# A change to a kernel

A Trainium2 kernel in raw Bass. Each change is traced through the code before it is run; then its result is given, and at the end why.

## The inputs

From the reference program:

~~~python
D_MODEL = 1024
BATCH = 1
SEQ = 512
DEPTH = 2
N_HEADS = 16
HEAD_DIM = D_MODEL // N_HEADS
D_FF = -(-8 * D_MODEL // (3 * 256)) * 256
N_A_LAYERS = DEPTH // 2
N_B_LAYERS = DEPTH - N_A_LAYERS
BLOCK = 128
ROPE_THETA = 10000.0
NORM_EPS = 1e-6
DILATED_BRANCHES = ((128, 1), (512, 4), (2048, 16))
DEPTH_2 = 1
CHUNK = 64
D_SHORT = D_MODEL
D_CONF = D_MODEL
SHORT_K = 3
CONF_K = 31
D_FF_2 = -(-8 * D_MODEL // (3 * 256)) * 256
N_MOD = 6
EPS = 1e-6
LN_EPS = 1e-5
SPLITS = (D_SHORT, 2 * D_SHORT, 3 * D_SHORT,
          3 * D_SHORT + D_CONF, 3 * D_SHORT + 2 * D_CONF,
          3 * D_SHORT + 2 * D_CONF + D_MODEL)
D_IN = 3 * D_SHORT + 2 * D_CONF + 2 * D_MODEL
_drawn_inputs = setup_inputs
def setup_inputs(seed=0):
    out = dict(first_inputs(seed))
    for name, value in second_inputs(seed + 1).items():
        if name != "x":
            out[name + "_2"] = value
    return out
def setup_inputs(seed=0):
    import zlib
    import numpy as np
    out = dict(_drawn_inputs(seed))
    spreads = {}
    factors = {'norm_mix': 3.285,
     'norm_kv': 8.0,
     'norm_ffn': 2.92,
     'norm_final': 2.728,
     'norm_mix_g_2': 3.016,
     'conv_conf_b_2': 27.103,
     'conf_ln_g_2': 51.937,
     'conf_ln_b_2': 183.037,
     'norm_ffn_g_2': 3.701}
    for name, (base, spread) in spreads.items():
        noise = np.random.default_rng([zlib.crc32(name.encode()), seed]).standard_normal(out[name].shape)
        drawn = base * np.exp(spread * noise) if base else spread * noise
        out[name] = __import__('jax').numpy.asarray(drawn.astype(out[name].dtype))
    for name, factor in factors.items():
        out[name] = (out[name] * factor).astype(out[name].dtype)
    return out
~~~

## The kernel

This version passes the check below. Parts that the changes do not touch are left out, as marked.

~~~python
from contextlib import ExitStack
import numpy as np
import concourse.bass as bass
from concourse import mybir
F32 = mybir.dt.float32
F32R = mybir.dt.float32r
BF16 = mybir.dt.bfloat16
ALU = mybir.AluOpType
ACT = mybir.ActivationFunctionType
P = 128
SEQ = 512
D = 1024
KD = D // P
HEADS = 16
HD = 64
# ... lines 16 to 18 left out
PARTS = (8, 8, 6)
# ... lines 20 to 23 left out
BLK = 128
NB = SEQ // BLK
NEG = -1e30
U_QKV = (0, 50)
U_WO = (12, 62)
U_FFN = (16, 66, 140)
U_CONF, U_SHORT, U_GA, U_GB, U_CO, U_OUT = 100, 108, 120, 128, 132, 136
# ... lines 31 to 40 stand in the diff
    0, 8, 16, 24, 32, 40, 48, 56, 64, 72, 80, 88, 96, 104)
V_SW = V_ADA + 48
V_CW = V_SW + KD * SHORT_K
V_ALL = V_CW + KD * CONF_K
# ... lines 45 to 56 left out
    half = HD // 2
# ... lines 58 to 80 left out
def wait_apart(eng, sem, value, passed):
    eng.wait_ge(sem, value)
    if not isinstance(value, int):
        eng.sem_inc(passed, 1)
def loop(eng, lo, hi, body, peel=False):
# ... lines 86 to 90 left out
def build_program(nc, x_t, const_d, vec_d, stream, ada_w, out_t):
    with ExitStack() as ctx:
        def sb(name, shape, dt=F32, stack=ctx):
            return stack.enter_context(nc.sbuf_tensor(name, shape, dt))
        def sem(name):
            return ctx.enter_context(nc.semaphore(name))
        h = sb("h", [P, KD, SEQ])
        xh, xl = sb("xh", [P, KD, SEQ], F32R), sb("xl", [P, KD, SEQ], F32R)
# ... lines 99 to 102 left out
        con = sb("con", [P, C_ALL])
        vec = sb("vec", [P, V_ALL])
        ntri, nones = sb("ntri", [P, P], F32R), sb("nones", [P, P], F32R)
        idb, maskb = sb("idb", [P, P], BF16), sb("maskb", [P, P], BF16)
        rstd = sb("rstd", [P, SEQ])
        ssum = sb("ssum", [P, SEQ])
        sq = [sb(f"sq{s}", [P, SEQ]) for s in range(2)]
# ... lines 110 to 133 stand in the diff
            aprod = sb("aprod", [P, KD, P], F32, r)
            asum = [sb(f"asum{s}", [P, P], F32, r) for s in range(2)]
        PADC = CONF_K - 1
        PADS = SHORT_K - 1
        cin = sb("cin", [P, KD, PADC + SEQ])
        acc = sb("acc", [P, KD, SEQ])
# ... lines 140 to 149 stand in the diff
        w_hi, w_lo = sem("w_hi"), sem("w_lo")
        used = sem("used")
        evac = [sem("evac0"), sem("evac1")]
        consts = sem("consts")
        cs_ready = sem("cs_ready")
        ss_clear = sem("ss_clear")
        sq_ready, sq_added = sem("sq_ready"), sem("sq_added")
# ... lines 157 to 163 left out
        x_hi, x_lo = sem("x_hi"), sem("x_lo")
        x2_hi, x2_lo = sem("x2_hi"), sem("x2_lo")
        z_done, z_abs, z_exp, z_ln = sem("z_done"), sem("z_abs"), sem("z_exp"), sem("z_ln")
        sp_ready, sp_hi, sp_lo, cum = sem("sp_ready"), sem("sp_hi"), sem("sp_lo"), sem("cum")
        w_exp = sem("w_exp")
        pv_done = sem("pv_done")
        qk_hi, qk_lo = sem("qk_hi"), sem("qk_lo")
        v_tr, v_nat = sem("v_tr"), sem("v_nat")
        perm, rot = sem("perm"), sem("rot")
# ... lines 173 to 179 stand in the diff
        ada_fold, ada_sum, ada_mm = sem("ada_fold"), sem("ada_sum"), sem("ada_mm")
        modc_ready, gmc_ready, y_ready = sem("modc_ready"), sem("gmc_ready"), sem("y_ready")
        padded = sem("padded")
# ... lines 183 to 189 left out
        passed = sem("passed")
        block = ctx.enter_context(nc.Block())
        def f32(ap):
            return ap.bitcast(F32)
# ... lines 194 to 197 left out
        ident = con[:, C_ID:C_ID + P]
        ones = con[:, C_ONE:C_ONE + P]
        ssum2 = con[:, C_COUNT:C_COUNT + SEQ]
        Q_IN, Q_FFN0, Q_MID, Q_FFN1, Q_FIN, Q_VAR, Q_FFN2, Q_OUT = range(8)
        S_IN, S_FFN0, S_MID, S_FFN1, S_FIN, S_MIX2, S_MEAN, S_VAR, S_FFN2, S_OUT = range(10)
# ... lines 203 to 249 left out
        def _(eng):
# ... lines 251 to 261 left out
            def residual(u0, rnd, gains=None, gains2=None, gains_sq=None, last=False):
                def pair(u):
                    for s in range(2):
# ... lines 265 to 274 left out
                        if gains_sq is not None:
                            wait_apart(eng, sq2_added, n + 1, passed)
                            eng.activation(tmp[s][:, :], tile(h, n), ACT.Square,
                                           scale=col(vec, gains_sq + n)).then_inc(sq2_ready, 1)
# ... lines 279 to 282 left out
            def attention(layer):
                base = PAIRS * layer
                def slot(i, par, gemm=True, attn=True):
                    p = 2 * i + par
                    a, gp = p - 1, p + base
                    def step(j):
                        g = 3 * par + j
                        return U_QKV[layer] + 3 * i + g // 2, g % 2
                    def split(j):
# ... lines 292 to 376 stand in the diff
                    slot(i + 1, 0)
                slot(PAIRS // 2 - 1, 1)
                slot(PAIRS // 2, 0, gemm=False)
            def ffn(which, hid, last):
                u, f = U_FFN[which], FT * which
                for part, nt in enumerate(PARTS):
# ... lines 383 to 439 left out
                    def step(j):
                        g = 3 * par + j
                        return U_SHORT + 3 * i + g // 2, g % 2
# ... lines 443 to 495 left out
        def _(eng):
            def split_lo(u, s):
                if isinstance(u, int) and u >= U_END:
                    return
                eng.wait_ge(w_hi, 2 * u + s + 1)
                eng.tensor_tensor(wl[s][:, :, :], raw[s][:, :, :], f32(wh[s][:, :, :]), ALU.subtract).then_inc(w_lo, 1)
# ... lines 502 to 525 left out
            def statistic(idx, eps, between=None):
                r = idx - (idx > S_MEAN)
                eng.wait_ge(stat, idx + 1)
                eng.tensor_scalar(var4[:, :], O[:, 0:NB], 1.0 / D, eps, ALU.mult, ALU.add).then_inc(var_ready, 1)
                eng.wait_ge(root_ready, r + 1)
                eng.tensor_tensor(tmp[0][:, :].rearrange("p (b t) -> p b t", b=NB),
                                  ident.unsqueeze(1).to_broadcast([P, NB, P]),
                                  root4[:, :].unsqueeze(2).to_broadcast([P, NB, P]), ALU.mult).then_inc(diag_ready, 1)
                if between is not None:
                    split_lo(*between)
                eng.wait_ge(spread, r + 1)
                eng.tensor_copy(rstd[:, :], O[:, :]).then_inc(rstd_ready, 1)
            def attention(layer):
                base = PAIRS * layer
                def slot(i, par, gemm=True, attn=True):
                    p = 2 * i + par
                    a, gp = p - 1, p + base
# ... lines 543 to 549 stand in the diff
                            wait(eng, qk_lo, 2 * gp)
                        else:
                            wait(eng, v_tr, gp)
                        if j == 0:
                            eng.scalar_tensor_tensor(qkv[j][:, :], G[s][:, :], HD ** -0.5, rstd[:, :], ALU.mult,
# ... lines 555 to 639 stand in the diff
                    slot(i + 1, 0)
                slot(PAIRS // 2 - 1, 1)
                slot(PAIRS // 2, 0, gemm=False)
            def ffn(which, last):
                u, f = U_FFN[which], FT * which
                for part, nt in enumerate(PARTS):
                    def hidden(v):
                        n = v - u
                        if which < 2:
                            eng.wait_ge(used, 2 * v + 1)
                            wait(eng, silu, n + f)
                            eng.tensor_tensor(gs[:, :], G[0][:, :], rstd[:, :], ALU.mult).then_inc(evac[0], 1)
# ... lines 652 to 696 left out
            def conv_end(t):
# ... lines 698 to 701 left out
                eng.scalar_tensor_tensor(tile(acc, t), tile(acc, t), col(vec, V_CB + t), tmp[0][:, :], ALU.add,
                                         ALU.add).then_inc(u_ready, 1)
# ... lines 704 to 707 left out
            eng.wait_ge(in_con, 16)
            for dst, c in ((ntri, C_NTRI), (nones, C_NONE), (idb, C_ID), (maskb, C_MASK)):
                eng.tensor_copy(dst[:, :], con[:, c:c + P]).then_inc(consts, 1)
            statistic(S_IN, EPS)
            eng.wait_ge(rstd_ready, 1)
            attention(0)
            residual(U_WO[0], x_before=KD, gains=V_FFN0)
# ... lines 715 to 720 stand in the diff
            residual(U_WO[1], x_before=3 * KD, gains=V_FFN1)
# ... lines 722 to 730 stand in the diff
            def diagonal():
                eng.tensor_tensor(tmp[0][:, :].rearrange("p (b t) -> p b t", b=NB),
                                  ident.unsqueeze(1).to_broadcast([P, NB, P]),
                                  root4[:, :].unsqueeze(2).to_broadcast([P, NB, P]), ALU.mult).then_inc(diag_ready, 1)
            def output(n):
                eng.scalar_tensor_tensor(h[:, n, :], h[:, n, :], vec[:, V_FIN + n:V_FIN + n + 1], rstd[:, :],
                                         ALU.mult, ALU.mult).then_inc(y_ready, 1)
            eng.wait_ge(stat, S_MIX2 + 1)
            eng.tensor_scalar(var4[:, :], O[:, 0:NB], 1.0 / D, EPS, ALU.mult, ALU.add).then_inc(var_ready, 1)
            eng.tensor_scalar(mean4[:, :], O[:, NB:2 * NB], 1.0 / D, None, ALU.mult).then_inc(sum2_ready, 1)
# ... lines 741 to 783 left out
                    def step(j):
                        g = 3 * par + j
                        return U_SHORT + 3 * i + g // 2, g % 2
# ... lines 787 to 887 left out
        def _(eng):
# ... lines 889 to 895 left out
            def add_round(rnd, second=False):
                with eng.Fori(0, KD // 2) as i:
                    for s in range(2):
                        add_square(s, 2 * i + s + 8 * rnd)
                        if second:
                            eng.wait_ge(sq2_ready, 2 * i + s + 1)
                            eng.wait_ge(sq2_added, 2 * i + s + 2)
                            eng.tensor_tensor(ssum2, ssum2, tmp[s][:, :], ALU.add).then_inc(sq2_added, 1)
            def inverse_root(idx, cleared):
                eng.wait_ge(var_ready, idx + 1)
                eng.tensor_tensor(root4[:, :], var4[:, :], mhalf[:, 0:1].to_broadcast([P, NB]), ALU.pow)\
                   .then_inc(root_ready, 1)
                clear(cleared)
            def attention(layer):
                base = PAIRS * layer
                def slot(i, par, gemm=True, attn=True):
                    p = 2 * i + par
# ... lines 913 to 919 stand in the diff
                        eng.tensor_tensor(qkv[j][:, :], qkv[j][:, :], con[:, C_COS:C_COS + SEQ],
                                          ALU.mult).then_inc(roped_c, 1)
                        eng.wait_ge(roped_c, 2 * p + j + 1)
                        eng.tensor_tensor(qkv[j][:, :], qkv[j][:, :], tmp[j][:, :], ALU.add).then_inc(roped, 1)
                    if layer == 0:
                        if gemm:
                            lo(qh, ql, 0)
# ... lines 927 to 1036 left out
        def _(eng):
# ... lines 1038 to 1052 left out
            def both(u, src_h, src_l, ready, before):
                for k in range(KD):
                    for s in range(2):
                        product(u, s, src_h, src_l, ready, before, ks=[k])
            def statistic(ready, count, total=ssum, at=0):
                eng.wait_ge(ready, count)
                for b in range(NB):
                    mm = eng.matmul(O[:, at + b:at + b + 1], total[:, BLK * b:BLK * b + BLK], ones[:, 0:1], start=True, stop=True)
                mm.then_inc(stat, 1)
            def spread_root(idx):
                eng.wait_ge(diag_ready, idx - (idx > S_MEAN) + 1)
                eng.matmul(O[:, :], ones, tmp[0][:, :], start=True, stop=True).then_inc(spread, 1)
            def attention(layer):
                base = PAIRS * layer
                x_before = 2 * KD * layer
                def slot(i, par, gemm=True, attn=True):
                    p = 2 * i + par
                    a, gp, ap = p - 1, p + base, 1 - par
                    def step(j):
                        g = 3 * par + j
                        return U_QKV[layer] + 3 * i + g // 2, g % 2
                    def project(lo, hi):
                        if not gemm:
                            for m in range(lo * 14 // 24, hi * 14 // 24):
                                product(U_WO[layer], m // 7, yh, yl, o_lo, base, ks=[m % 7])
                            return
                        for j in range(3):
                            ks = range(max(lo - 8 * j, 0), min(hi - 8 * j, 8))
                            u, s = step(j)
                            if len(ks) == 0:
                                continue
                            if layer == 1 and j > 0:
# ... lines 1085 to 1232 stand in the diff
                    slot(i + 1, 0)
                slot(PAIRS // 2 - 1, 1)
                slot(PAIRS // 2, 0, gemm=False)
            def modulation(j, s):
                eng.wait_ge(ada_sum, j + 1)
                eng.matmul(col(M, j), asum[s][:, :], ones[:, 0:1], start=True, stop=True).then_inc(ada_mm, 1)
# ... lines 1239 to 1315 left out
    g, u, at = tiles(gate), tiles(up), 0
# ... lines 1317 to 1330 left out
    turn = lambda *ts: np.stack(ts, 1).reshape(-1, P, KD, P)
# ... lines 1332 to 1364 left out
~~~

## The check

Each version is built for the chip and then run in the instruction-level simulator with its race detector on. The run must end, and the outputs must be finite and agree with the reference within bounds. A version can fail by a data race, a semaphore race, a deadlock, NaN or inf, wrong values, a read of memory that it has not written, or a refusal by the build. The simulator fills memory that was never written with NaN and refuses most reads of bytes that still belong to an earlier tile.

## Change 1, to the kernel above

~~~diff
--- before.py
+++ after.py
@@ -31,10 +31,14 @@
 ADA_TILES = PARTS[0] + KD + PARTS[1]
 assert ADA_TILES * 2 == 48
 U_END = U_FFN[2] + (2 * FT + len(PARTS) * KD) // 2
-CHUNKS = ((0, 384), (384, 768), (768, 1280))
-OFF_K = {3: 0, 2: 128, 1: 384, 0: 768}
 OFF_Q = {0: 0, 1: 128, 2: 384, 3: 768}
 TRI = 1280
+BANKS = 5
+TURNS = ((2, 1), (1, 3), (3, 2), (0, 0))
+def key_strip(hh, b):
+    return {0: (3 + hh, 0), 1: (1 - hh, 0), 2: (2, 256 * hh), 3: (1 - hh, 384)}[b]
+def query_strip(hh, b):
+    return key_strip(hh, NB - 1 - b)
 C_ID, C_ONE, C_NTRI, C_NONE, C_MASK, C_PERM, C_COS, C_SIN, C_COUNT = 0, 128, 256, 384, 512, 640, 768, 1280, 1792
 C_ALL = C_COUNT + TRI
 V_MIX0, V_MIX1, V_KV, V_FFN0, V_FFN1, V_FIN, V_MIX2, V_CB, V_LG, V_LB, V_FFN2, V_FIN2, V_C, V_ADA = (
@@ -110,24 +114,21 @@
         tmp = [sb(f"tmp{s}", [P, SEQ]) for s in range(2)]
         modc = sb("modc", [P, 48])
         cs = sb("cs", [P, KD])
-        small = sb("small", [P, 16])
+        small = sb("small", [P, 32])
         var4, root4 = sb("var4", [P, NB]), sb("root4", [P, NB])
         mean4 = sb("mean4", [P, NB])
         gmc = sb("gmc", [P, 16])
         mhalf = sb("mhalf", [P, 1])
         with ExitStack() as r:
-            sph, spl, wa = sb("sph", [P, TRI], F32R, r), sb("spl", [P, TRI], F32R, r), sb("wa", [P, TRI], F32, r)
+            sph, spl = [sb(n, [P, BANKS, SEQ], F32R, r) for n in ("sph", "spl")]
         with ExitStack() as r:
             ma, sgb = sb("ma", [P, KD, SEQ], F32, r), sb("sgb", [P, KD, SEQ], F32, r)
         x2h, x2l = sb("x2h", [P, KD, SEQ], F32R), sb("x2l", [P, KD, SEQ], F32R)
         with ExitStack() as r:
-            qh = [sb(f"qh{i}", [P, SEQ], F32R, r) for i in range(2)]
-            ql = [sb(f"ql{i}", [P, SEQ], F32R, r) for i in range(2)]
-            kh = [sb(f"kh{i}", [P, SEQ], F32R, r) for i in range(2)]
-            kl = [sb(f"kl{i}", [P, SEQ], F32R, r) for i in range(2)]
+            qh, ql, kh, kl = [sb(n, [P, SEQ], F32R, r) for n in ("qh", "ql", "kh", "kl")]
             qkv = [sb(f"qkv{i}", [P, SEQ], F32, r) for i in range(3)]
-            vn = [sb(f"vn{i}", [P, NB, P], F32, r) for i in range(2)]
-            ez, sp = sb("ez", [P, TRI], F32, r), sb("sp", [P, TRI], F32, r)
+            vn = sb("vn", [P, NB, P], F32, r)
+            ez, sp = [sb(n, [P, BANKS, SEQ], F32, r) for n in ("ez", "sp")]
         with ExitStack() as r:
             gs, us, si, af = [sb(n, [P, SEQ], F32, r) for n in ("gs", "us", "si", "af")]
             araw = [sb(f"araw{s}", [P, KD, P], F32, r) for s in range(2)]
@@ -140,10 +141,9 @@
         csb, sgt = sb("csb", [P, SEQ]), sb("sgt", [P, SEQ])
         cv = sb("cv", [P, PADS + SEQ])
         G = [ctx.enter_context(nc.psum_tensor(f"G{s}", [P, SEQ], F32)) for s in range(2)]
-        Z = [ctx.enter_context(nc.psum_tensor(f"Z{s}", [P, SEQ], F32)) for s in range(3)]
+        Z = [ctx.enter_context(nc.psum_tensor(f"Z{s}", [P, SEQ], F32)) for s in range(BANKS)]
         O = ctx.enter_context(nc.psum_tensor("O", [P, SEQ], F32))
-        T = ctx.enter_context(nc.psum_tensor("T", [P, SEQ], F32))
-        M = ctx.enter_context(nc.psum_tensor("M", [P, SEQ], F32))
+        M = Z[BANKS - 1]
         in_vec, in_con = sem("in_vec"), sem("in_con")
         in_h = [sem(f"in_h{n}") for n in range(KD)]
         landed = [sem("landed0"), sem("landed1")]
@@ -173,7 +173,7 @@
         roped_c, roped = sem("roped_c"), sem("roped")
         o_hi, o_lo = sem("o_hi"), sem("o_lo")
         zmax, zneg, p_exp, rden = sem("zmax"), sem("zneg"), sem("p_exp"), sem("rden")
-        den_diag, p_tr = sem("den_diag"), sem("p_tr")
+        p_norm, p_tr = sem("p_norm"), sem("p_tr")
         p_cp_a, p_cp_d = sem("p_cp_a"), sem("p_cp_d")
         silu, a_raw, a_hi, a_lo = sem("silu"), sem("a_raw"), sem("a_hi"), sem("a_lo")
         ada_land = [sem("ada_land0"), sem("ada_land1")]
@@ -292,85 +292,82 @@
                         if gemm:
                             u, s = step(j)
                             split_hi(u + 1, s)
-                    def scores_a(hh):
-                        n = 3 * (2 * a + hh)
-                        for c, (lo, hi) in enumerate(CHUNKS):
+                    def scores_a(chunks):
+                        n = BANKS * a
+                        for c in chunks:
                             eng.wait_ge(z_done, n + c + 1)
-                            eng.activation(ez[:, lo:hi], Z[c][:, 0:hi - lo], ACT.Abs).then_inc(z_abs, 1)
-                        for c, (lo, hi) in enumerate(CHUNKS):
+                            eng.activation(ez[:, c, :], Z[c][:, :], ACT.Abs).then_inc(z_abs, 1)
+                        for c in chunks:
                             eng.wait_ge(z_abs, n + c + 1)
-                            eng.activation(ez[:, lo:hi], ez[:, lo:hi], ACT.Exp, scale=-1.0).then_inc(z_exp, 1)
-                        for c, (lo, hi) in enumerate(CHUNKS):
+                            eng.activation(ez[:, c, :], ez[:, c, :], ACT.Exp, scale=-1.0).then_inc(z_exp, 1)
+                        for c in chunks:
                             eng.wait_ge(z_exp, n + c + 1)
-                            eng.activation(ez[:, lo:hi], ez[:, lo:hi], ACT.Ln, bias=1.0).then_inc(z_ln, 1)
-                    def weights_a(hh):
-                        n = 3 * (2 * a + hh)
-                        for c, (lo, hi) in enumerate(CHUNKS):
-                            eng.wait_ge(cum, n + c + 1)
-                            eng.activation(wa[:, lo:hi], Z[c][:, 0:hi - lo], ACT.Exp).then_inc(w_exp, 1)
+                            eng.activation(ez[:, c, :], ez[:, c, :], ACT.Ln, bias=1.0).then_inc(z_ln, 1)
+                    def weights_a(chunks):
+                        for c in chunks:
+                            eng.wait_ge(cum, BANKS * a + c + 1)
+                            eng.activation(ez[:, c, :], Z[c][:, :], ACT.Exp).then_inc(w_exp, 1)
                     def exp_b(hh):
                         eng.wait_ge(zneg, 2 * a + hh + 1)
                         for b in range(NB):
-                            o, w = OFF_Q[b], BLK * (b + 1)
-                            eng.activation(ez[:, o:o + w], sp[:, o:o + w], ACT.Exp, bias=small[:, 4 + b:5 + b],
-                                           accum_out=small[:, 8 + b:9 + b]).then_inc(p_exp, 1)
-                    def copy_b(hh):
-                        for c in (0, 2):
-                            lo, hi = CHUNKS[c]
-                            eng.wait_ge(p_tr, 3 * (2 * a + hh) + c + 1)
-                            eng.activation(sp[:, lo:hi], Z[c][:, 0:hi - lo], ACT.Copy).then_inc(p_cp_a, 1)
+                            c, o = query_strip(hh, b)
+                            w = BLK * (b + 1)
+                            at = 16 * hh + b
+                            eng.activation(ez[:, c, o:o + w], sp[:, c, o:o + w], ACT.Exp, bias=small[:, at + 4:at + 5],
+                                           accum_out=small[:, at + 8:at + 9]).then_inc(p_exp, 1)
+                    def copy_b(c, turn):
+                        eng.wait_ge(p_tr, BANKS * a + turn)
+                        eng.activation(sp[:, c, :], Z[c][:, :], ACT.Copy).then_inc(p_cp_a, 1)
                     def copy_hi(dst, j):
                         if layer == 0:
                             u, s = step(j)
                             eng.wait_ge(evac[s], u + 1)
                         else:
                             eng.wait_ge(roped, 2 * p + j + 1)
-                        eng.activation(dst[par][:, :], qkv[j][:, :], ACT.Copy).then_inc(qk_hi, 1)
+                        eng.activation(dst[:, :], qkv[j][:, :], ACT.Copy).then_inc(qk_hi, 1)
                     def values():
                         eng.wait_ge(v_tr, gp)
-                        eng.activation(vn[1 - par][:, :, :].rearrange("p b d -> p (b d)"), T[:, :],
-                                       ACT.Copy).then_inc(v_nat, 1)
+                        eng.activation(vn[:, :, :].rearrange("p b d -> p (b d)"), O[:, :], ACT.Copy).then_inc(v_nat, 1)
                     def out_hi():
-                        wait_apart(eng, pv_done, 2 * gp, passed)
+                        wait_apart(eng, pv_done, gp, passed)
                         eng.activation(tile(yh, a), O[:, :], ACT.Copy).then_inc(o_hi, 1)
                     if layer == 0:
                         if attn:
-                            scores_a(0)
+                            scores_a((0, 1, 2))
+                            values()
+                            scores_a((3, 4))
                         split(0)
                         if attn:
-                            weights_a(0)
-                            values()
+                            weights_a((0, 1, 2))
                         if gemm:
                             copy_hi(qh, 0)
                         if attn:
-                            scores_a(1)
+                            weights_a((3, 4))
                         split(1)
-                        if gemm:
-                            copy_hi(kh, 1)
-                        if attn:
-                            weights_a(1)
-                        split(2)
-                        if attn:
-                            out_hi()
-                    else:
-                        if attn:
-                            exp_b(0)
-                            values()
-                        split(0)
-                        if attn:
-                            copy_b(0)
-                        if gemm:
-                            copy_hi(qh, 0)
-                        if attn:
-                            exp_b(1)
-                        split(1)
-                        if attn:
-                            copy_b(1)
-                        split(2)
                         if gemm:
                             copy_hi(kh, 1)
                         if attn:
                             out_hi()
+                        split(2)
+                    else:
+                        if attn:
+                            values()
+                            exp_b(0)
+                        split(0)
+                        if attn:
+                            exp_b(1)
+                            copy_b(1, 1)
+                        if gemm:
+                            copy_hi(qh, 0)
+                        if attn:
+                            copy_b(2, 3)
+                            copy_b(4, 5)
+                        split(1)
+                        if attn:
+                            out_hi()
+                        if gemm:
+                            copy_hi(kh, 1)
+                        split(2)
                 slot(0, 0, attn=False)
                 with eng.Fori(0, PAIRS // 2 - 1) as i:
                     slot(i, 1)
@@ -543,7 +540,10 @@
                     def step(j):
                         g = 3 * par + j
                         return U_QKV[layer] + 3 * i + g // 2, g % 2
-                    def project(j):
+                    def split_step(j):
+                        u, s = step(j)
+                        split_lo(u + 1, s)
+                    def project(j, split=True):
                         u, s = step(j)
                         eng.wait_ge(used, 2 * u + s + 1)
                         if j < 2:
@@ -555,85 +555,89 @@
                                                      ALU.mult).then_inc(evac[s], 1)
                         else:
                             eng.tensor_tensor(qkv[j][:, :], G[s][:, :], rstd[:, :], ALU.mult).then_inc(evac[s], 1)
-                        split_lo(u + 1, s)
-                    def scores_a(hh):
-                        n = 3 * (2 * a + hh)
-                        for chunks in ((0, 1), (2,)):
-                            for c in chunks:
-                                lo, hi = CHUNKS[c]
-                                eng.wait_ge(z_ln, n + c + 1)
-                                eng.scalar_tensor_tensor(sp[:, lo:hi], Z[c][:, 0:hi - lo], 0.0, ez[:, lo:hi], ALU.max,
-                                                         ALU.add).then_inc(sp_ready, 1)
-                            for c in chunks:
-                                lo, hi = CHUNKS[c]
-                                eng.wait_ge(sp_ready, n + c + 1)
-                                eng.tensor_copy(sph[:, lo:hi], sp[:, lo:hi]).then_inc(sp_hi, 1)
-                            for c in chunks:
-                                lo, hi = CHUNKS[c]
-                                eng.wait_ge(sp_hi, n + c + 1)
-                                eng.tensor_tensor(spl[:, lo:hi], sp[:, lo:hi], f32(sph[:, lo:hi]),
-                                                  ALU.subtract).then_inc(sp_lo, 1)
+                        if split:
+                            split_step(j)
+                    def scores_a(chunks):
+                        n = BANKS * a
+                        for c in chunks:
+                            eng.wait_ge(z_ln, n + c + 1)
+                            eng.scalar_tensor_tensor(sp[:, c, :], Z[c][:, :], 0.0, ez[:, c, :], ALU.max,
+                                                     ALU.add).then_inc(sp_ready, 1)
+                        for c in chunks:
+                            eng.wait_ge(sp_ready, n + c + 1)
+                            eng.tensor_copy(sph[:, c, :], sp[:, c, :]).then_inc(sp_hi, 1)
+                        for c in chunks:
+                            eng.wait_ge(sp_hi, n + c + 1)
+                            eng.tensor_tensor(spl[:, c, :], sp[:, c, :], f32(sph[:, c, :]),
+                                              ALU.subtract).then_inc(sp_lo, 1)
                     def maxima_b(hh):
                         n = 2 * a + hh
                         for b in range(NB):
-                            o, w = OFF_Q[b], BLK * (b + 1)
-                            c = (0, 0, 1, 2)[b]
-                            z0 = o - CHUNKS[c][0]
-                            wait_apart(eng, z_done, 3 * (2 * (gp - 1) + hh) + c + 1, passed)
-                            eng.tensor_tensor_reduce(sp[:, o:o + w], Z[c][:, z0:z0 + w],
-                                                     con[:, C_COUNT + o:C_COUNT + o + w], 1.0, -3e38, ALU.add,
-                                                     ALU.max, small[:, b:b + 1]).then_inc(zmax, 1)
+                            c, o = query_strip(hh, b)
+                            w, at = BLK * (b + 1), C_COUNT + OFF_Q[b]
+                            wait_apart(eng, z_done, BANKS * (gp - 1) + c + 1, passed)
+                            eng.tensor_tensor_reduce(sp[:, c, o:o + w], Z[c][:, o:o + w], con[:, at:at + w], 1.0, -3e38,
+                                                     ALU.add, ALU.max, small[:, 16 * hh + b:16 * hh + b + 1])\
+                               .then_inc(zmax, 1)
                         eng.wait_ge(zmax, NB * n + NB)
-                        eng.tensor_scalar(small[:, 4:8], small[:, 0:4], -1.0, None, ALU.mult).then_inc(zneg, 1)
-                    def inverse_b(hh):
+                        eng.tensor_scalar(small[:, 16 * hh + 4:16 * hh + 8], small[:, 16 * hh:16 * hh + 4], -1.0, None,
+                                          ALU.mult).then_inc(zneg, 1)
+                    def normalise_b(hh):
                         n = 2 * a + hh
                         eng.wait_ge(p_exp, NB * n + NB)
-                        eng.reciprocal(small[:, 12:16], small[:, 8:12]).then_inc(rden, 1)
+                        eng.reciprocal(small[:, 16 * hh + 12:16 * hh + 16], small[:, 16 * hh + 8:16 * hh + 12])\
+                           .then_inc(rden, 1)
                         eng.wait_ge(rden, n + 1)
-                        eng.tensor_tensor(sq[hh][:, :].rearrange("p (b t) -> p b t", b=NB),
-                                          ident.unsqueeze(1).to_broadcast([P, NB, P]),
-                                          small[:, 12:16].unsqueeze(2).to_broadcast([P, NB, P]),
-                                          ALU.mult).then_inc(den_diag, 1)
-                    def copy_b(hh):
-                        lo, hi = CHUNKS[1]
-                        eng.wait_ge(p_tr, 3 * (2 * a + hh) + 2)
-                        eng.tensor_copy(sp[:, lo:hi], Z[1][:, 0:hi - lo]).then_inc(p_cp_d, 1)
+                        for b in range(NB):
+                            c, o = query_strip(hh, b)
+                            w, at = BLK * (b + 1), 16 * hh + 12 + b
+                            eng.tensor_scalar(ez[:, c, o:o + w], ez[:, c, o:o + w], small[:, at:at + 1], None,
+                                              ALU.mult).then_inc(p_norm, 1)
+                    def copy_b(c, turn):
+                        eng.wait_ge(p_tr, BANKS * a + turn)
+                        eng.tensor_copy(sp[:, c, :], Z[c][:, :]).then_inc(p_cp_d, 1)
                     def rotate(j):
                         eng.wait_ge(perm, 2 * p + j + 1)
-                        eng.tensor_tensor(tmp[j][:, :], T[:, :], con[:, C_SIN:C_SIN + SEQ], ALU.mult).then_inc(rot, 1)
+                        eng.tensor_tensor(tmp[j][:, :], (O, Z[4])[j][:, :], con[:, C_SIN:C_SIN + SEQ],
+                                          ALU.mult).then_inc(rot, 1)
                     def out_lo():
                         eng.wait_ge(o_hi, gp)
                         eng.tensor_tensor(tile(yl, a), O[:, :], f32(tile(yh, a)), ALU.subtract).then_inc(o_lo, 1)
                     if layer == 0:
                         if attn:
-                            scores_a(0)
+                            scores_a((0, 1, 2))
+                            scores_a((3,))
+                            scores_a((4,))
                         if gemm:
                             project(0)
                             project(1)
                         if attn:
-                            scores_a(1)
+                            out_lo()
                         if gemm:
                             project(2)
                     else:
                         if attn:
                             maxima_b(0)
-                            inverse_b(0)
-                        if gemm:
-                            project(0)
+                            maxima_b(1)
+                        if gemm:
+                            project(0, False)
+                        if attn:
+                            normalise_b(0)
+                        if gemm:
                             rotate(0)
+                            split_step(0)
                         if attn:
-                            copy_b(0)
-                            maxima_b(1)
-                            inverse_b(1)
-                        if gemm:
-                            project(1)
+                            copy_b(3, 2)
+                            normalise_b(1)
+                            copy_b(0, 4)
+                        if gemm:
+                            project(1, False)
+                            split_step(1)
                             rotate(1)
                         if attn:
-                            copy_b(1)
+                            out_lo()
                         if gemm:
                             project(2)
-                    if attn:
-                        out_lo()
                 slot(0, 0, attn=False)
                 with eng.Fori(0, PAIRS // 2 - 1) as i:
                     slot(i, 1)
@@ -715,6 +719,9 @@
             statistic(S_FFN0, EPS, between=(U_FFN[0] + 1, 0))
             eng.wait_ge(rstd_ready, 2)
             ffn(0, lambda u: residual(u, x_before=2 * KD, gains=V_MIX1, x2_before=0, gains2=V_KV))
+            half = ADA_TILES
+            eng.wait_ge(ada_mm, half)
+            eng.tensor_tensor(modc[:, 0:half], M[:, 0:half], vec[:, V_ADA:V_ADA + half], ALU.add).then_inc(modc_ready, 1)
             statistic(S_MID, EPS)
             eng.wait_ge(rstd_ready, 3)
             attention(1)
@@ -722,9 +729,10 @@
             statistic(S_FFN1, EPS, between=(U_FFN[1] + 1, 0))
             eng.wait_ge(rstd_ready, 4)
             ffn(1, lambda u: residual(u))
-            eng.wait_ge(ada_mm, 48)
-            eng.tensor_tensor(modc[:, :], M[:, 0:48], vec[:, V_ADA:V_ADA + 48], ALU.add).then_inc(modc_ready, 1)
-            eng.wait_ge(modc_ready, 1)
+            eng.wait_ge(ada_mm, 2 * half)
+            eng.tensor_tensor(modc[:, half:2 * half], M[:, half:2 * half], vec[:, V_ADA + half:V_ADA + 2 * half],
+                              ALU.add).then_inc(modc_ready, 1)
+            eng.wait_ge(modc_ready, 2)
             for at, scale, gain in ((0, M_SC1, V_MIX2), (KD, M_SC2, V_FFN2)):
                 eng.scalar_tensor_tensor(gmc[:, at:at + KD], modc[:, scale:scale + KD], 1.0, vec[:, gain:gain + KD],
                                          ALU.add, ALU.mult).then_inc(gmc_ready, 1)
@@ -913,7 +921,7 @@
                     a, gp = p - 1, p + base
                     def lo(dst_h, dst_l, j):
                         eng.wait_ge(qk_hi, 2 * gp + j + 1)
-                        eng.tensor_tensor(dst_l[par][:, :], qkv[j][:, :], f32(dst_h[par][:, :]),
+                        eng.tensor_tensor(dst_l[:, :], qkv[j][:, :], f32(dst_h[:, :]),
                                           ALU.subtract).then_inc(qk_lo, 1)
                     def rotate(j):
                         eng.wait_ge(rot, 2 * p + j + 1)
@@ -1085,148 +1093,143 @@
                                 product(u, s, x2h, x2l, x2_lo, 0, ks=ks)
                             else:
                                 product(u, s, xh, xl, x_lo, x_before, ks=ks)
-                    def scores(hh):
-                        rows = slice(HD * hh, HD * hh + HD)
-                        if hh == 0:
-                            eng.wait_ge(qk_lo, 2 * gp)
-                        for c in range(3):
-                            if hh == 1 and layer == 0:
-                                eng.wait_ge(w_exp, 3 * 2 * a + c + 1)
-                            strips = {0: (3, 2), 1: (1,), 2: (0,)}[c] if layer == 0 else {0: (0, 1), 1: (2,), 2: (3,)}[c]
-                            for m, b in enumerate(strips):
-                                blk = slice(BLK * b, BLK * b + BLK)
-                                if layer == 0:
-                                    o = OFF_K[b] - CHUNKS[c][0]
+                    def masks():
+                        for c, places in enumerate(((0, 384), (0, 384), (0, 256), (0,), (0,))):
+                            for m, o in enumerate(places):
+                                eng.matmul(Z[c][:, o:o + BLK], idb[:, :], maskb[:, :], start=m == 0, stop=False,
+                                           skip_group_check=True)
+                    def scores():
+                        eng.wait_ge(qk_lo, 2 * gp)
+                        if layer == 0:
+                            masks()
+                        st, mv = ((kh, kl), (qh, ql)) if layer == 0 else ((qh, ql), (kh, kl))
+                        for turn in TURNS:
+                            for x, y in ((0, 0), (0, 1), (1, 0)):
+                                for hh, b in enumerate(turn):
+                                    rows = slice(HD * hh, HD * hh + HD)
                                     w = SEQ - BLK * b
-                                    out = Z[c][:, o:o + w]
-                                    st, mv = (kh[ap], kl[ap]), (qh[ap], ql[ap])
-                                    cols = slice(BLK * b, SEQ)
-                                else:
-                                    o = OFF_Q[b] - CHUNKS[c][0]
-                                    w = BLK * (b + 1)
-                                    out = Z[c][:, o:o + w]
-                                    st, mv = (qh[ap], ql[ap]), (kh[ap], kl[ap])
-                                    cols = slice(0, w)
-                                for x, y in ((0, 0), (0, 1), (1, 0)):
-                                    mm = eng.matmul(out, st[x][rows, blk], mv[y][rows, cols],
-                                                    start=(m == 0 and x == 0 and y == 0), stop=False,
-                                                    skip_group_check=True)
-                                if layer == 0:
-                                    mm = eng.matmul(out[:, 0:BLK], idb[:, :], maskb[:, :], start=False, stop=False,
-                                                    skip_group_check=True)
-                            mm.then_inc(z_done, 1)
-                    def cumulate(hh):
-                        n = 3 * (2 * a + hh)
-                        for c, strips in enumerate(((3, 2), (1,), (0,))):
-                            eng.wait_ge(sp_lo, n + c + 1)
-                            for b in strips:
-                                o = OFF_K[b] - CHUNKS[c][0]
-                                for later in range(b, NB):
-                                    w = SEQ - BLK * later
-                                    at = o + BLK * (later - b)
-                                    for part in (sph, spl):
-                                        mm = eng.matmul(Z[c][:, at:at + w], (ntri if later == b else nones)[:, :],
-                                                        part[:, OFF_K[later]:OFF_K[later] + w], start=False,
-                                                        stop=False, skip_group_check=True)
+                                    c, o = key_strip(hh, b)
+                                    if layer == 0:
+                                        blk, cols = slice(BLK * b, BLK * b + BLK), slice(BLK * b, SEQ)
+                                    else:
+                                        blk, cols = slice(w - BLK, w), slice(0, w)
+                                    first = layer == 1 and x == 0 and y == 0 and (b < 2 or (b, hh) == (2, 0))
+                                    mm = eng.matmul(Z[c][:, o:o + w], st[x][rows, blk], mv[y][rows, cols], start=first,
+                                                    stop=False, skip_group_check=True)
+                                    if x == 1 and (b == 0 or b == 3 or (b, hh) == (2, 1)):
+                                        mm.then_inc(z_done, 1)
+                    def suffix(hh, b, later):
+                        c, o = key_strip(hh, b)
+                        cl, ol = key_strip(hh, later)
+                        w, at = SEQ - BLK * later, o + BLK * (later - b)
+                        for part in (sph, spl):
+                            mm = eng.matmul(Z[c][:, at:at + w], (ntri if later == b else nones)[:, :],
+                                            part[:, cl, ol:ol + w], start=False, stop=False, skip_group_check=True)
+                        return mm
+                    def cumulate_near():
+                        eng.wait_ge(sp_lo, BANKS * a + 3)
+                        for hh in (1, 0):
+                            for b, later in ((3, 3), (1, 1), (1, 2), (1, 3)):
+                                mm = suffix(hh, b, later)
                             mm.then_inc(cum, 1)
+                        for hh in (0, 1):
+                            for later in (2, 3):
+                                mm = suffix(hh, 2, later)
+                        mm.then_inc(cum, 1)
+                        for hh in (0, 1):
+                            for later in (1, 2, 3):
+                                suffix(hh, 0, later)
+                    def cumulate_far():
+                        for hh in (0, 1):
+                            eng.wait_ge(sp_lo, BANKS * a + 4 + hh)
+                            suffix(hh, 0, 0).then_inc(cum, 1)
                     def transpose_b(hh):
-                        eng.wait_ge(den_diag, 2 * a + hh + 1)
-                        for c, strips in enumerate(((3, 2), (1,), (0,))):
-                            for b in strips:
-                                for q in range(b, NB):
-                                    o = OFF_K[b] - CHUNKS[c][0] + BLK * (q - b)
-                                    at = OFF_Q[q] + BLK * b
-                                    mm = eng.matmul(Z[c][:, o:o + BLK], ez[:, at:at + BLK], sq[hh][:, BLK * q:BLK * q + BLK],
-                                                start=True, stop=True)
-                            mm.then_inc(p_tr, 1)
-                    def weighted(hh):
-                        rows = slice(HD * hh, HD * hh + HD)
-                        n = 2 * a + hh
-                        if hh == 0:
-                            eng.wait_ge(v_nat, gp)
+                        eng.wait_ge(zneg, 2 * a + 2)
+                        eng.wait_ge(p_norm, NB * (2 * a + hh) + NB)
+                        for b in ((1, 3, 0, 2), (2, 1, 3, 0))[hh]:
+                            c, o = key_strip(hh, b)
+                            for q in range(b, NB):
+                                cq, oq = query_strip(hh, q)
+                                at = oq + BLK * b
+                                mm = eng.transpose(Z[c][:, o + BLK * (q - b):o + BLK * (q - b) + BLK],
+                                                   ez[:, cq, at:at + BLK], ident)
+                            if b == 3 or b == 0 or (b, hh) == (2, 1):
+                                mm.then_inc(p_tr, 1)
+                    def weighted():
+                        eng.wait_ge(v_nat, gp)
                         for b in (3, 2, 1, 0):
                             if layer == 0:
-                                eng.wait_ge(w_exp, 3 * n + (3, 2, 1, 1)[b])
-                            elif b == 1:
-                                eng.wait_ge(p_cp_d, n + 1)
-                            else:
-                                eng.wait_ge(p_cp_a, 2 * n + (2, 0, 1, 1)[b])
+                                eng.wait_ge(w_exp, BANKS * a + (5, 3, 3, 2)[b])
+                            elif b == 3:
+                                eng.wait_ge(rot, 2 * p + gemm)
+                                eng.wait_ge(p_cp_a, 3 * a + 1)
+                                eng.wait_ge(p_cp_d, 2 * a + 2)
+                            elif b != 1:
+                                eng.wait_ge(p_cp_a, 3 * a + (3, 0, 2)[b])
                             w = SEQ - BLK * b
-                            src = (wa if layer == 0 else sp)[:, OFF_K[b]:OFF_K[b] + w]
-                            mm = eng.matmul(O[rows, BLK * b:SEQ], vn[ap][:, b, rows], src, start=b == 3, stop=b == 0,
-                                            skip_group_check=True)
+                            for hh in range(2):
+                                rows = slice(HD * hh, HD * hh + HD)
+                                c, o = key_strip(hh, b)
+                                mm = eng.matmul(O[rows, BLK * b:SEQ], vn[:, b, rows], (ez if layer == 0 else sp)[:, c, o:o + w],
+                                                start=b == 3, stop=b == 0, skip_group_check=True)
                         mm.then_inc(pv_done, 1)
                     def values():
                         u, s = step(-1)
                         eng.wait_ge(evac[s], u + 1)
-                        if layer == 1:
-                            eng.wait_ge(rot, 2 * p)
                         for b in range(NB):
-                            mm = eng.transpose(T[:, BLK * b:BLK * b + BLK], qkv[2][:, BLK * b:BLK * b + BLK], ident)
+                            mm = eng.transpose(O[:, BLK * b:BLK * b + BLK], qkv[2][:, BLK * b:BLK * b + BLK], ident)
                         mm.then_inc(v_tr, 1)
                     def swap(j):
                         u, s = step(j)
                         eng.wait_ge(evac[s], u + 1)
                         if j == 0:
                             wait(eng, v_nat, gp)
-                        else:
-                            eng.wait_ge(rot, 2 * p + 1)
-                        eng.matmul(T[:, :], con[:, C_PERM:C_PERM + P], qkv[j][:, :], start=True, stop=True)\
+                        eng.matmul((O, Z[4])[j][:, :], con[:, C_PERM:C_PERM + P], qkv[j][:, :], start=True, stop=True)\
                            .then_inc(perm, 1)
-                    if layer == 0:
-                        if attn:
-                            scores(0)
-                        if attn:
-                            project(0, 8)
-                        else:
-                            both(U_QKV[0], xh, xl, x_lo, 0)
-                            eng.wait_ge(in_con, 16)
-                            eng.wait_ge(consts, 4)
-                            statistic(sq_added, KD)
-                            spread_root(S_IN)
-                            project(16, 24)
-                            return
+                    if layer == 0 and attn:
+                        scores()
+                        project(0, 2)
+                        values()
+                        project(2, 12)
+                        cumulate_near()
+                        project(12, 14)
+                        cumulate_far()
+                        project(14, 18)
+                        weighted()
+                        project(18, 24)
+                    elif layer == 0:
+                        both(U_QKV[0], xh, xl, x_lo, 0)
+                        eng.wait_ge(in_con, 16)
+                        eng.wait_ge(consts, 4)
+                        statistic(sq_added, KD)
+                        spread_root(S_IN)
+                        project(16, 24)
+                    elif attn:
+                        project(0, 4)
+                        scores()
+                        values()
+                        project(4, 10)
+                        if gemm:
+                            swap(0)
+                        project(10, 12)
+                        transpose_b(0)
+                        project(12, 15)
+                        transpose_b(1)
+                        project(15, 17)
+                        weighted()
+                        if gemm:
+                            swap(1)
+                        project(17, 24)
+                    else:
+                        project(0, 8)
+                        statistic(sq_added, KD * (Q_MID + 1))
                         project(8, 10)
-                        if attn:
-                            cumulate(0)
-                            values()
-                        project(10, 12)
-                        if attn:
-                            scores(1)
-                            weighted(0)
-                        project(12, 22)
-                        if attn:
-                            cumulate(1)
-                        project(22, 24)
-                        if attn:
-                            weighted(1)
-                    else:
-                        project(0, 4)
-                        if attn:
-                            scores(0)
-                            values()
-                        project(4, 8)
-                        if not attn:
-                            statistic(sq_added, KD * (Q_MID + 1))
-                        project(8, 10)
-                        if not attn:
-                            spread_root(S_MID)
-                        if attn:
-                            transpose_b(0)
-                        if gemm:
-                            swap(0)
-                        project(10, 14)
-                        if attn:
-                            weighted(0)
-                            scores(1)
-                        project(14, 20)
-                        if attn:
-                            transpose_b(1)
-                        if gemm:
-                            swap(1)
-                        project(20, 24)
-                        if attn:
-                            weighted(1)
+                        spread_root(S_MID)
+                        swap(0)
+                        project(10, 17)
+                        eng.wait_ge(modc_ready, 1)
+                        swap(1)
+                        project(17, 24)
                 slot(0, 0, attn=False)
                 with eng.Fori(0, PAIRS // 2 - 1) as i:
                     slot(i, 1)
~~~

### Trace

1. The hunks, in order.
- Constants: CHUNKS and OFF_K go. BANKS=5, TURNS, `key_strip` and `query_strip` come in.
- Buffers: `small` widens to 32 columns; sph, spl, ez and sp become [P,5,512]; wa is dropped; qh, ql, kh, kl and vn become single.
- PSUM: Z grows to 5 banks, T goes, M becomes Z[4]. G(2)+Z(5)+O(1) = 8 banks.
- Semaphores: den_diag is replaced by p_norm.
- ACT: `scores_a` and `weights_a` take bank lists and ez now holds the weights. exp_b and copy_b are re-addressed, values reads O, and both orders change.
- DVE: the same regrouping, plus `normalise_b`, rotate from (O, Z[4]) and an earlier out_lo. modc is read in two halves.
- Pool: single destinations.
- PE: masks first, interleaved scores, `cumulate_near`/`cumulate_far`, merged weighted, transposes, new waits.

2. Strip map. hh=0: b1 is bank 1 at 0, b3 bank 1 at 384, b2 bank 2 at 0, b0 bank 3. hh=1: b1 is bank 0 at 0, b3 bank 0 at 384, b2 bank 2 at 256, b0 bank 4. Widths are 384, 128, 256, 512, so every bank is exactly full with no overlap.

3. Do the z_done increments name the right banks? Turn (2,1) gives none. Turn (1,3) increments on hh1 b3 (bank 0). Turn (3,2) increments on hh0 b3 (bank 1), then hh1 b2 (bank 2). Turn (0,0) gives banks 3 and 4. The order is 0..4, so `n + c + 1` matches.

4. Start flags. Layer 0: the mask at m==0 clears a bank's bits and sets its first 128 columns. The second mask overwrites its own clear columns. Scores then add on the masks and overwrite elsewhere. Layer 1: `first` is true for b0, b1 and (2,0). (2,1) and both b3 strips land on clear columns. By the Trainium skill's PSUM page, a matmul without first_mm overwrites there. Sound.

5. Row tiles: hh0 uses rows 0:64 and hh1 rows 64:128. The neighbouring pairs are banks 2/0, 1/0, 1/2 and 3/4. Bank 2 is used by hh0 in turn 0 and by hh1 only in turn 2, with a whole turn between. No adjacent half-row matmuls share a bank.

6. Is O free for `values()` in layer 0? It waits `evac[s] >= u + 1` for step(-1), which DVE project(2) increments. In the preceding slot that follows `out_lo()`, which waits o_hi. `weighted` waits `v_nat`, after ACT has read O. Both reuses are ordered.

7. Single qh/kh in layer 0, pair a: ACT `copy_hi(qh, 0)` comes after z_done reached 5a+5, so the scores have read qh and ql. Pool's lo follows qk_hi. vn is rewritten after the next v_tr, which PE issues after weighted, and MATMULs complete in program order. Closed.

8. Layer 0 softplus against cumulate. PE:
`eng.wait_ge(sp_lo, BANKS * a + 3)`
With a=0 this passes at sp_lo=3. DVE's `scores_a((0, 1, 2))` gives exactly three sp_lo increments. Its next call, `scores_a((3,))`, then reads `Z[c][:, :]` with c=3 and writes sp[:,3,:]. `scores_a((4,))` reads Z[4] later still.

What does cumulate_near write? hh=1: b3 and b1 to bank 0, cum=1. hh=0: bank 1, cum=2. b=2: bank 2, cum=3. Then:
`for later in (1, 2, 3): suffix(hh, 0, later)`
For hh=0, key_strip(0,0) is (3,0). later=1 writes Z[3][:,128:512], later=2 [256:512], later=3 [384:512]. For hh=1 the same columns of Z[4]. The sph/spl operands come from banks 0 to 2, so three increments cover those reads. Do they cover the reads of Z[3] and Z[4] by other engines?

9. Candidate orderings for that write.
- DVE's read of Z[3] signals sp_ready=4, then sp_hi=4, sp_lo=4. PE waits for sp_lo 4 only in `cumulate_far`, after these writes.
- ACT's Abs of Z[3] and Z[4] comes after its `values()`. Its results are signalled by z_abs, z_exp and z_ln, and DVE needs only z_ln=3 for sp_lo=3.
- Could `project(2, 12)` order it through weights? It covers k 2..7 of j=0 and k 0..3 of j=1. `split_step(j)` prepares u+1 on the same s, two steps ahead, so steps 0 and 1 were split in the preceding slot. Only step 2 depends on this slot's DVE project(0), and PE reaches it at 16. The G banks of steps 0 and 1 were likewise evacuated in the preceding slot.
- PE's `values()` waits evac of step(-1), also earlier. The body of product is left out; its printed arguments name only weight, input and readiness counts.

So nothing printed orders PE's suffix writes into Z[3] and Z[4] after DVE's scalar_tensor_tensor reads, nor after ACT's Abs. The old code waited `sp_lo, n + c + 1` for the bank being written. A late read would see z plus suffix sums, and the PSUM page makes a TensorE write against another engine's read in one bank and quadrant a collision.

10. A middle trip, a=3: the wait is 18, while the reads of banks 3 and 4 give sp_ready 19 and 20. The last, a=7: wait 38 against 39 and 40. The same gap occurs in every pair.

11. Remaining layer 0. weighted's w_exp counts by b are 5,3,3,2 for b=0..3: b3 needs banks 0,1 (2), b2 bank 2 (3), b0 all (5). weights_a writes ez after cum, itself behind sp_lo for the near banks and for each far bank. O starts at b==3 for each half, in different quadrants. Good.

12. Layer 1. transpose_b waits zneg 2a+2, so both maxima have read Z. p_tr order: bank 1 (1), bank 3 (2), bank 2 (3), bank 0 (4), bank 4 (5). The copies use (1,1), (3,2), (2,3), (0,4), (4,5), which matches. weighted waits p_cp_a 1, p_cp_d 2 for b3; 2 for b2; 3 for b0. swap(1) into Z[4] follows p_cp_a 3a+3. The next scores wait qk_lo, behind rotation. swap(0) waits v_nat, and weighted waits `rot, 2 * p + gemm` before O.

13. M=Z[4]: the first half of modc is read with `ada_mm >= 24`, and PE waits modc_ready 1 before swap(1) in the first layer 1 slot. Later Z[4] use is behind it. Closed.

14. Weighing: the one fault met is the unordered PE write to Z[3]/Z[4] against DVE (and ACT) reads, from the first layer 0 pair. Values may even survive on a kind schedule, since PE first works through banks 0 to 2, but the access is unordered for a race detector. The forecast is a data race.

Verdict before the run: it fails with a data race (chance of passing: 12 in 100).

### Result

The version failed with a data race.

~~~text
PsumBankConflict: PSUM bank conflict (core 0): PE WRITE(Z2) and the earlier PE WRITE(Z2) both use PSUM bank 4, partitions 0-31, and nothing orders them: the earlier instruction is PE instruction #90 and engine PE is only synchronized with PE instructions through #53. PSUM collision: two Tensor Engine matmuls from different row tiles (stationary operands at SBUF partitions 0 and 64, tiling mode 64x128) write the same PSUM bank quadrant (partitions 0-127 and 0-127) without ordering. The PE array runs different row tiles of one tiling mode concurrently; on trn2 this is NRT error 1004 (PSUM_COLLISION) at 4 or more fp32 columns per matmul and silently wrong sums at 1-2 columns.
Prior Instruction I-7302 :  PE Matmult out=[dt.float32@Z2_set:[[512, 128], [1, 256]]] in=[dt.float32r@qh_set+256:[[512, 64], [1, 256]], dt.float32r@kl_set+256:[[512, 64], [1, 128]]] start_tensor_calc=False stop_tensor_calc=False tile_size=(64, 128) tile_position=(0, 0) 
Current Instruction I-7311 :  PE Matmult out=[dt.float32@Z2_set+256:[[512, 128], [1, 256]]] in=[dt.float32r@qh_set+33024:[[512, 64], [1, 256]], dt.float32r@kh_set+33024:[[512, 64], [1, 128]]] start_tensor_calc=False stop_tensor_calc=False tile_size=(64, 128) tile_position=(64, 0) 
~~~

## Trying a fix

The message names two layer 0 score products into Z2: instruction #90, qh/kl on rows 0-63 (turn `(2, 1)`, hh=0), then qh/kh on rows 64-127 (turn `(3, 2)`, hh=1). PE has waited only through #53. The change's `TURNS` with `key_strip`, whose `2: (2, 256 * hh)` puts both heads in bank 2, sets it off; a turn between them is no completion wait. A repair can make PE wait. Bank 0's `z_done` increment ends turn `(1, 3)`, after #90 in program order, and its count is 5(gp-1)+1 in both layers, so it serves without a new semaphore or layout. The Z3/Z4 gap of steps 8 to 10 is a second missing wait; those suffix products belong behind each far bank's own `sp_lo` wait.

~~~diff
--- before.py
+++ after.py
@@ -1105,4 +1105,6 @@
                         st, mv = ((kh, kl), (qh, ql)) if layer == 0 else ((qh, ql), (kh, kl))
                         for turn in TURNS:
+                            if turn == (3, 2):
+                                eng.wait_ge(z_done, BANKS * (gp - 1) + 1)
                             for x, y in ((0, 0), (0, 1), (1, 0)):
                                 for hh, b in enumerate(turn):
@@ -1137,11 +1139,10 @@
                                 mm = suffix(hh, 2, later)
                         mm.then_inc(cum, 1)
-                        for hh in (0, 1):
-                            for later in (1, 2, 3):
-                                suffix(hh, 0, later)
                     def cumulate_far():
                         for hh in (0, 1):
                             eng.wait_ge(sp_lo, BANKS * a + 4 + hh)
-                            suffix(hh, 0, 0).then_inc(cum, 1)
+                            for later in range(NB):
+                                mm = suffix(hh, 0, later)
+                            mm.then_inc(cum, 1)
                     def transpose_b(hh):
                         eng.wait_ge(zneg, 2 * a + 2)
~~~

The wait counts an increment PE has already issued, so it cannot deadlock, and it covers the hh=0 writes of Z2 before the hh=1 ones, in both layers. The moved products follow sp_lo 5a+4 and 5a+5, after the DVE and ACT reads of their bank; `cum` still totals five per pair. The risk left is a hidden race from the re-laid buffers, which share memory with left-out feed-forward code, or from Z4 shared with M. Chance of passing: 71 in 100.

The patched version passed the check.

The run confirms that the patch passes the check; the patched version was not run on a chip. It cures the bank 2 pair by a real wait. That wait stands before the whole turn `(3, 2)`, so hh=0's bank 1 products also wait, and it counts turn `(1, 3)` too. The suffix products give up their early place before `project(12, 14)`. No run tested that hunk alone. The printed code shows no other place to mend.

## Why change 1 failed

The rule comes from the message and the PSUM page: software must order different row tiles of one tiling mode that write one quadrant of one bank, and disjoint columns do not help. The old `scores(hh)` kept the heads apart: in layer 0 by its wait on `w_exp`, in layer 1 by `weighted(0)` with its waits on `p_cp_a` and `p_cp_d`.

The message and the PSUM page call an overlap harmful, but the TensorE page has matmuls start and complete in order. Whether these two, with eight matmuls between them, would overlap on a chip is not run and unclear.

The trace in hindsight. The forecast was right, but by another cause than the one reported. Step 5 places the strips rightly but draws the wrong conclusion: "No adjacent half-row matmuls share a bank" was taken as enough, and "a whole turn between" is program distance, not a wait. Step 14 weighs "the one fault met" and so misses an earlier one, in the first scores.

Steps 8 to 10 name a second fault, likely real though no message shows it. The patched version lacks it: all suffix writes to banks 3 and 4 now stand in `cumulate_far` behind `sp_lo` at 5a+4+hh, which also follows ACT's Abs through `z_ln`. Step 9 leaned partly on the left-out body of product.

To carry over. When a change packs half-row matmuls of two heads into one PSUM bank, list every pair of different row tiles of one tiling mode that write the same quadrant of that bank and require a completion wait or an explicit drain between them; disjoint columns or intervening matmuls do not satisfy the checker.
